# A change to a kernel

A Trainium2 kernel in Tile for eight cores. Each change is traced through the code before it is run; then its result is given, and at the end why.

## The inputs

From the reference program:

~~~python
D_MODEL = 1024
BATCH = 1
SEQ = 512
DEPTH = 2
N_META = 16
MLA_HEADS = 8
MLA_Q_RANK = 256
MLA_KV_RANK = 128
MLA_NOPE = 64
MLA_ROPE = 32
MLA_V = 64
ROPE_THETA = 10000.0
ATT_BLOCK = 128
DN_HEADS = 4
DN_DK = 128
DN_DV = 128
DN_CONV = 4
DN_CHUNK = 64
CV_CH = 512
CV_WIDTH = 31
D_FF = 2816
N_EXPERTS = 8
TOP_K = 2
D_FF_EXPERT = 1408
ALPHA = (2 * DEPTH) ** 0.25
BETA = (8 * DEPTH) ** -0.25
EPS = 1e-6
NEG_INF = -1e30
MLA_QK = MLA_NOPE + MLA_ROPE
DN_QKV = 2 * DN_HEADS * DN_DK + DN_HEADS * DN_DV
IN_SIZES = (MLA_Q_RANK, MLA_KV_RANK, MLA_ROPE, DN_QKV, DN_HEADS * DN_DV, DN_HEADS, DN_HEADS, CV_CH, CV_CH, D_MODEL, D_MODEL, D_MODEL)
IN_COLS = sum(IN_SIZES)
kernel_name = 'hybrid_gated_mla_deltanet_conformer_moe'
~~~

The reference program's inputs, by name, type and shape, before any split over the cores:

~~~text
x: bfloat16 [1, 512, 1024]
meta_tokens: bfloat16 [16, 1024]
w_in: bfloat16 [2, 1024, 6568]
mla_q_norm: bfloat16 [2, 256]
mla_w_uq: bfloat16 [2, 256, 768]
mla_kv_norm: bfloat16 [2, 128]
mla_w_ukv: bfloat16 [2, 128, 1024]
dn_conv_w: bfloat16 [2, 4, 1536]
dn_a_log: bfloat16 [2, 4]
dn_dt_bias: bfloat16 [2, 4]
dn_o_norm: bfloat16 [2, 128]
cv_dw_w: bfloat16 [2, 31, 512]
cv_dw_b: bfloat16 [2, 512]
cv_ln_g: bfloat16 [2, 512]
cv_ln_b: bfloat16 [2, 512]
w_br_mla: bfloat16 [2, 512, 1024]
w_br_dn: bfloat16 [2, 512, 1024]
w_br_cv: bfloat16 [2, 512, 1024]
w_mix_out: bfloat16 [2, 1024, 1024]
ln1_g: bfloat16 [2, 1024]
ln1_b: bfloat16 [2, 1024]
ln2_g: bfloat16 [2, 1024]
ln2_b: bfloat16 [2, 1024]
ffn_w_gate: bfloat16 [1, 1024, 2816]
ffn_w_up: bfloat16 [1, 1024, 2816]
ffn_w_down: bfloat16 [1, 2816, 1024]
moe_w_router: bfloat16 [1, 1024, 8]
moe_w_gate: bfloat16 [1, 8, 1024, 1408]
moe_w_up: bfloat16 [1, 8, 1024, 1408]
moe_w_down: bfloat16 [1, 8, 1408, 1024]
~~~

## The kernel

This version passes the check below. Parts that the changes do not touch are left out, as marked.

~~~python
import numpy as np
import ml_dtypes
import concourse.bass as bass
from concourse import mybir
BF = mybir.dt.bfloat16
HF = mybir.dt.float16
F32 = mybir.dt.float32
I32 = mybir.dt.int32
AF = mybir.ActivationFunctionType
OP = mybir.AluOpType
AX = mybir.AxisListType
G8 = [list(range(8))]
ALPHA = 4.0 ** 0.25
EPS = 1e-6
CORES = ("core_a", "core_b", "hbm")
O_Z, O_B, O_A, O_CA, O_CB, O_G = 1952, 2464, 2468, 2472, 2984, 3496
DBG = None
def input_shard_spec():
    return {
        "x": (None, CORES, None),
        "meta_tokens": (CORES, None),
        "mla_w_uq": (None, None, CORES),
        "mla_w_ukv": (None, None, CORES),
        "ffn_w_gate": (None, None, CORES),
        "ffn_w_up": (None, None, CORES),
        "moe_w_gate": (None, CORES, None, None),
        "moe_w_up": (None, CORES, None, None),
        "moe_w_down": (None, CORES, None, None),
    }
def _consts():
# ... lines 31 to 61 left out
    valid = np.concatenate([valid, np.broadcast_to(valid[:, 0:1], (2, 32, 5))], 1)
    return dict(
        cb=cb.reshape(128, -1), cm=cm.reshape(128, -1), cf=cf.reshape(128, -1), mt=mt.astype(np.float32),
        cs=cs.reshape(8 * 66, 32).astype(np.float32), eye=eye.astype(np.float32),
        valid=valid.reshape(256, 5).astype(np.float32),
    )
def kernel(tc, ins, outs):
    nc = tc.nc
    out = outs[0]
    V, S, P, T, Y = nc.vector, nc.scalar, nc.gpsimd, nc.tensor, nc.sync
    C = {k: nc.inline_tensor(v, name="c_" + k) for k, v in _consts().items()}
# ... lines 73 to 77 left out
    with es:
        cp = es.enter_context(tc.sbuf_pool(name="const", bufs=1))
        wp = es.enter_context(tc.sbuf_pool(name="wts", bufs=1))
        ap = es.enter_context(tc.sbuf_pool(name="act", bufs=1))
        pb = es.enter_context(tc.psum_pool(name="pb", bufs=2))
        ps = es.enter_context(tc.psum_pool(name="ps", bufs=2))
        pd = es.enter_context(tc.psum_pool(name="pd", bufs=2))
        def dn():
            return pd.tile([128, 512], F32, name="dn", tag="dn")
        def big():
            return pb.tile([128, 1024], F32, name="big", tag="big")
        def sm(dt=F32):
            return ps.tile([128, 512 if dt == F32 else 1024], dt, name="sm", tag="sm")
        def mm(o, l, r, st=True, sp=True):
            T.matmul(o, lhsT=l, rhs=r, start=st, stop=sp)
        def tap(name, a):
            if DBG == name:
                p, f = a.shape[0], a.free_size()
                P.dma_start(out=out[0, 0:p, 0:f], in_=a)
        cb = cp.tile([128, 8, 128], HF, name="cb")
        Y.dma_start(out=cb[:], in_=C["cb"][:, :].rearrange("p (a b) -> p a b", a=8))
        ident, ones, hb, sl, upi, b8, b32, b128 = [cb[:, i] for i in range(8)]
        cm_ = cp.tile([128, 3, 128], BF, name="cm")
        Y.dma_start(out=cm_[:], in_=C["cm"][:, :].rearrange("p (a b) -> p a b", a=3))
        identb, mneg, onesb = [cm_[:, i] for i in range(3)]
        cf = cp.tile([128, 4, 128], F32, name="cf")
        Y.dma_start(out=cf[:], in_=C["cf"][:, :].rearrange("p (a b) -> p a b", a=4))
        ut, msgn, onesf, idf = [cf[:, i] for i in range(4)]
        mt = cp.tile([128, 528], F32, name="mt")
        Y.dma_start(out=mt[:], in_=C["mt"][:, :])
        cst = cp.tile([66, 32], F32, name="cst")
        Y.dma_start(out=cst[:], in_=C["cs"][bass.ds(pid * 66, 66), :])
        hot = cp.tile([128, 8], F32, name="hot")
        Y.dma_start(out=hot[:], in_=C["eye"][bass.ds(pid, 1), :].rearrange("o (p f) -> (o p) f", f=8))
        valid = cp.tile([128, 5], F32, name="valid")
        Y.dma_start(out=valid[:], in_=C["valid"][bass.ds(pid % 2 * 128, 128), :])
        def bc(a, n, ax):
            a = a.unsqueeze(ax)
            sh = list(a.shape)
            sh[ax] = n
            return a.to_broadcast(sh)
        hres = ap.tile([128, 8, 66], F32, name="hres", tag="hres", bufs=2)
        x0 = ap.tile([66, 1024], BF, name="x0", tag="gR")
        Y.dma_start(out=x0[0:2, :], in_=ins["meta_tokens"][:, :])
        Y.dma_start(out=x0[2:66, :], in_=ins["x"][0])
        hown = ap.tile([128, 8, 66], HF, name="hown", tag="hown")
        for h in range(2):
            pt = sm(BF)
            for k in range(4):
                T.transpose(pt[:, k * 66:(k + 1) * 66], x0[:, (4 * h + k) * 128:(4 * h + k + 1) * 128], identb[0:66, 0:66])
            V.tensor_copy(hown[:, 4 * h:4 * h + 4, :], pt[:, 0:264].rearrange("p (k x) -> p k x", k=4))
            S.copy(hres[:, 4 * h:4 * h + 4, :], pt[:, 0:264].rearrange("p (k x) -> p k x", k=4))
        def gather(o, i):
            with tc.collective(replica_groups=G8, shared_outs=[o], sems=1) as cc:
                (r,) = cc.sems
                n = cc.remote_dma_broadcast_einops(o, i, remote_sem=r, repeat="R p f -> S p R f")
                cc.wait_inc(r, n, acquire=[o])
        def gather_tok(own, k, nm, pad=0):
            n0 = own.shape[2] - 64
            gx = ap.tile([128, k, pad + 528], HF, name=nm + "x", tag=nm + "x")
            if pad:
                P.memset(gx[:, :, 0:pad], 0.0)
            om = ap.tile([128, k, 2], HF, name=nm + "om")
            P.tensor_copy(om[:], own[:, :, 0:2])
            gr = ap.tile([128, 8, 2 * k], HF, name=nm + "r")
            xv = gx[:, :, pad + 16:pad + 528].rearrange("p k (r x) -> p k r x", r=8)
            with tc.collective(replica_groups=G8, shared_outs=[xv, gr[:]], sems=2) as cc:
                n = cc.remote_dma_broadcast_einops(xv, own[:, :, n0:n0 + 64], remote_sem=cc.sems[0], repeat="R p k x -> S p k R x")
                n2 = cc.remote_dma_broadcast_einops(gr[:], om[:].rearrange("p k x -> p (k x)"), remote_sem=cc.sems[1], repeat="R p f -> S p R f")
                cc.wait_inc(cc.sems[0], n, acquire=[xv])
                cc.wait_inc(cc.sems[1], n2, acquire=[gr[:]])
            P.tensor_copy(gx[:, :, pad:pad + 16].rearrange("p k (r x) -> p k r x", r=8), gr[:].rearrange("p r (k x) -> p k r x", k=k))
            return gx
        def load_params(l):
            pr = ap.tile([128, 128], BF, name="pr")
            P.memset(pr[:], 0.0)
            w = ins["dn_conv_w"]
            Y.dma_start(out=pr[0:4, :], in_=w[l][:, bass.ds(pid // 2 * 128, 128)])
            Y.dma_start(out=pr[4:8, :], in_=w[l][:, bass.ds(pid // 2 * 128 + 512, 128)])
            Y.dma_start(out=pr[8:12, :], in_=w[l][:, bass.ds(pid // 2 * 128 + 1024, 128)])
            cw = ins["cv_dw_w"]
            Y.dma_start(
                out=pr[12:27, :].rearrange("m (t c) -> m t c", t=2),
                in_=cw[l][0:30, bass.ds(pid * 64, 64)].rearrange("(m t) c -> m t c", t=2))
            Y.dma_start(out=pr[27:28, 0:64], in_=cw[l][30:31, bass.ds(pid * 64, 64)])
            Y.dma_start(out=pr[28:29, 0:64], in_=ins["cv_dw_b"][l:l + 1, bass.ds(pid * 64, 64)])
            Y.dma_start(out=pr[29:30, :], in_=ins["mla_kv_norm"][l:l + 1, :])
            Y.dma_start(out=pr[30:32, :], in_=ins["mla_q_norm"][l].rearrange("(a b) -> a b", a=2))
            Y.dma_start(out=pr[32:33, :], in_=ins["dn_o_norm"][l:l + 1, :])
            for i, n in enumerate(["cv_ln_g", "cv_ln_b"]):
                Y.dma_start(out=pr[33 + 4 * i:37 + 4 * i, :].rearrange("q (r p) -> q r p", r=8),
                            in_=ins[n][l].rearrange("(r q p) -> q r p", r=8, q=4))
            for i, n in enumerate(["ln1_g", "ln1_b", "ln2_g", "ln2_b"]):
                Y.dma_start(out=pr[41 + 8 * i:49 + 8 * i, :], in_=ins[n][l].rearrange("(a b) -> a b", a=8))
            pt = sm(BF)
            T.transpose(pt[:, 0:128], pr[:], identb)
            prt = cp.tile([128, 128], F32, name=f"prt{l}")
            V.tensor_copy(prt[:], pt[:, 0:128])
            prb = cp.tile([128, 128], HF, name=f"prb{l}")
            V.tensor_copy(prb[:], pt[:, 0:128])
            negA = cp.tile([128, 2], F32, name=f"negA{l}")
            alog = cp.tile([128, 2], BF, name="alog")
            Y.dma_start(out=alog[:, 0:1], in_=ins["dn_a_log"][l:l + 1, bass.ds(pid // 2, 1)].rearrange("a b -> (a b)").partition_broadcast(128))
            Y.dma_start(out=alog[:, 1:2], in_=ins["dn_dt_bias"][l:l + 1, bass.ds(pid // 2, 1)].rearrange("a b -> (a b)").partition_broadcast(128))
            S.activation(negA[:, 0:1], alog[:, 0:1], AF.Exp)
            V.tensor_scalar(negA[:, 0:1], negA[:, 0:1], -1.0, None, op0=OP.mult)
            V.tensor_copy(negA[:, 1:2], alog[:, 1:2])
            dg = {}
            for nm, pc in (("k", 4), ("q", 0), ("v", 8)):
                dg[nm] = cp.tile([128, 4, 128], HF, name="dg" + nm)
                for j in range(4):
                    V.tensor_scalar(dg[nm][:, j, :], ident, prt[:, pc + j:pc + j + 1], None, op0=OP.mult)
            wst = cp.tile([128, 16, 64], HF, name="wst")
            for o in (0, 64):
                V.scalar_tensor_tensor(wst[o:o + 64], bc(ident[o:o + 64, o:o + 64], 16, 1), 0.5, bc(prb[o:o + 64, 12:28], 64, 2), op0=OP.mult, op1=OP.mult)
            return prt, negA, dg, wst
        def load_mixer_weights(l):
            w = ins["w_in"][l]
            W = {}
            kp = "(k p) n -> p k n"
            W["a"] = wp.tile([128, 8, 416], BF, name="wa")
            for k in range(0, 8, 4):
                Y.dma_start(out=W["a"][:, k:k + 4], in_=w[k * 128:(k + 4) * 128, 0:416].rearrange(kp, p=128))
            W["ba"] = wp.tile([128, 8, 2], BF, name="wba")
            for nm, off in [("k", 928), ("q", 416), ("v", 1440), ("z", O_Z)]:
                W[nm] = wp.tile([128, 8, 128], BF, name="w" + nm)
                Y.dma_start(out=W[nm][:], in_=w[:, bass.ds(pid // 2 * 128 + off, 128)].rearrange(kp, p=128))
                if nm == "q":
                    Y.dma_start(out=W["ba"][:, :, 0:1], in_=w[:, bass.ds(pid // 2 + O_B, 1)].rearrange(kp, p=128))
                    Y.dma_start(out=W["ba"][:, :, 1:2], in_=w[:, bass.ds(pid // 2 + O_A, 1)].rearrange(kp, p=128))
            W["uq"] = wp.tile([128, 2, 128], BF, name="wuq")
            uq = ins["mla_w_uq"][l]
            Y.dma_start(out=W["uq"][:, :, 0:96], in_=uq.rearrange(kp, p=128))
            Y.dma_start(out=W["uq"][:, :, 96:112], in_=uq[:, 80:96].rearrange(kp, p=128))
            Y.dma_start(out=W["uq"][:, :, 112:128], in_=uq[:, 64:80].rearrange(kp, p=128))
            W["ukv"] = wp.tile([128, 128], BF, name="wukv")
            Y.dma_start(out=W["ukv"][:], in_=ins["mla_w_ukv"][l])
            W["cv"] = wp.tile([128, 8, 128], BF, name="wcv")
            Y.dma_start(out=W["cv"][:, :, 0:64], in_=w[:, bass.ds(pid * 64 + O_CA, 64)].rearrange(kp, p=128))
            Y.dma_start(out=W["cv"][:, :, 64:128], in_=w[:, bass.ds(pid * 64 + O_CB, 64)].rearrange(kp, p=128))
            W["g"] = wp.tile([128, 8, 3, 128], BF, name="wg")
            for b in range(3):
                Y.dma_start(out=W["g"][:, :, b, :], in_=w[:, bass.ds(pid * 128 + (O_G + b * 1024), 128)].rearrange(kp, p=128))
            return W
        def load_tail_weights(l):
            W = {}
            for n in ["cv", "mla", "dn"]:
                W[n] = wp.tile([128, 4, 1024], BF, name="wbr_" + n, tag="wbr_" + n)
                src = ins["w_br_" + n][l].rearrange("(q p) n -> q p n" if n == "dn" else "(r q p) n -> q r p n", q=4, **({} if n == "dn" else {"r": 8}))
                for q in range(4):
                    Y.dma_start(out=W[n][:, q, :], in_=src[q])
            W["mix"] = wp.tile([128, 8, 1024], BF, name="wmix", tag="wmix")
            src = ins["w_mix_out"][l].rearrange("(k p) n -> p k n", p=128)
            for k in range(8):
                Y.dma_start(out=W["mix"][:, k, :], in_=src[:, k, :])
            return W
        def rsq(src, n, nm, scale, eps=EPS):
            p = src.shape[0]
            x = ap.tile([p, n], F32, name="rx" + nm)
            y = ap.tile([p, n], F32, name="ry" + nm)
            a = ap.tile([p, n], F32, name="ra" + nm)
# ... lines 239 to 241 left out
            for _ in range(3):
                V.scalar_tensor_tensor(a[:], y[:], -0.5, y[:], op0=OP.mult, op1=OP.mult)
                V.tensor_tensor(a[:], a[:], x[:], op=OP.mult)
                V.scalar_tensor_tensor(y[:], a[:], 1.5, y[:], op0=OP.add, op1=OP.mult)
            return y[:]
        def send(rx, src, pat, **kw):
            with tc.collective(replica_groups=G8, shared_outs=[rx[:]], sems=1) as cc:
                i_ = cc.remote_dma_broadcast_einops(rx[:], src, remote_sem=cc.sems[0], rearrange=pat, **kw)
                cc.wait_inc(cc.sems[0], i_, acquire=[rx[:]])
        TOK = "R (q p) S x -> S (R p) q x"
        def c_path(hown, W, prt):
            c = sm()
            for k in range(8):
                mm(c[0:66, 0:416], hown[:, k, :], W["a"][:, k, :], k == 0, k == 7)
            ca = ap.tile([66, 416], F32, name="ca", tag="d_zg")
            V.tensor_copy(ca[:], c[0:66, 0:416])
            ss = ap.tile([66, 2], F32, name="ss")
            jk = ap.tile([66, 256], F32, name="jk", tag="d_Sg")
            S.activation(jk[:], c[0:66, 0:256], AF.Square, scale=1.0 / 16, accum_out=ss[:, 0:1])
            S.activation(jk[:, 0:128], c[0:66, 256:384], AF.Square, scale=128.0 ** -0.5, accum_out=ss[:, 1:2])
            cn = ap.tile([66, 512], HF, name="cn", tag="d_D")
            P.memset(cn[:, 384:448], 0.0)
            t1 = ap.tile([66, 4, 16], F32, name="ropet")
            k1, k2, co, si = ca[:, 384:400], ca[:, 400:416], cst[:, 0:16], cst[:, 16:32]
            P.tensor_tensor(t1[:, 0], k1, co, op=OP.mult)
            P.tensor_tensor(t1[:, 1], k2, si, op=OP.mult)
            P.tensor_tensor(t1[:, 2], k2, co, op=OP.mult)
            P.tensor_tensor(t1[:, 3], k1, si, op=OP.mult)
            for o in (448, 480):
                P.tensor_tensor(cn[:, o:o + 16], t1[:, 0], t1[:, 1], op=OP.subtract)
                P.tensor_tensor(cn[:, o + 16:o + 32], t1[:, 2], t1[:, 3], op=OP.add)
            rr = rsq(ss[:], 2, "c", 1.0)
            V.tensor_scalar(cn[:, 0:256], ca[:, 0:256], rr[:, 0:1], None, op0=OP.mult)
            V.tensor_scalar(cn[:, 256:384], ca[:, 256:384], rr[:, 1:2], None, op0=OP.mult)
            ct = sm(HF)
            for i in range(4):
                T.transpose(ct[:, i * 66:(i + 1) * 66], cn[:, i * 128:(i + 1) * 128], ident[0:66, 0:66])
            cgo = ap.tile([128, 4, 66], HF, name="cgo")
            for i, pc in ((0, 30), (1, 31), (2, 29)):
                S.mul(cgo[:, i, :], ct[:, i * 66:(i + 1) * 66], prt[:, pc:pc + 1])
            S.copy(cgo[:, 3, :], ct[:, 198:264])
            return gather_tok(cgo, 4, "cg")
        def mixer(l, hown, hx, W, PR):
            prt, negA, dgs, wst = PR
            nt, x0_ = (66, 2) if l == 0 else (64, 0)
            with tc.high_priority():
                cx = c_path(hown, W, prt)
            rx = {}
            for n in ("mla", "cv"):
                rx[n] = ap.tile([128, 4, nt], HF, name="rx_" + n)
            rx["dn"] = ap.tile([128, 8, nt], HF, name="rx_dn")
            rx["g"] = ap.tile([128, 8, 3, nt], HF, name="rx_g")
            def proj(w, meta=True):
                p = big()
                for k in range(8):
                    mm(p[:, 0:512], w(k), hx[:, k, 32:544], k == 0, k == 7)
                if meta:
                    for k in range(8):
                        mm(p[:, 512:528], w(k), hx[:, k, 16:32], k == 0, k == 7)
                return p
            def to_rm(fn, t, src):
                fn(t[:, :, x0_:x0_ + 64], src[:, 0:512].rearrange("p (r x) -> p r x", r=8))
                if l == 0:
                    fn(t[:, :, 0:2], src[:, 512:528].rearrange("p (r x) -> p r x", r=8))
            p = proj(lambda k: W["cv"][:, k, :])
            tb = ap.tile([64, 528], F32, name="tb", tag="tb")
            S.activation(tb[:], p[64:128, 0:528], AF.Tanh, scale=0.5)
            hc = ap.tile([128, 560], HF, name="hc")
            P.memset(hc[:, 0:30], 0.0)
            P.memset(hc[:, 540:560], 0.0)
            for o, b in ((0, 30), (64, 29)):
                V.scalar_tensor_tensor(hc[o:o + 64, b + 16:b + 528], tb[:, 0:512], 1.0, p[0:64, 0:512], op0=OP.add, op1=OP.mult)
                V.scalar_tensor_tensor(hc[o:o + 64, b:b + 16], tb[:, 512:528], 1.0, p[0:64, 512:528], op0=OP.add, op1=OP.mult)
            p = big()
            for m in range(16):
                mm(p[0:64, 0:512], wst[:, m, :], hc[:, 16 + 2 * m:16 + 2 * m + 512], m == 0, m == 15)
            if l == 0:
                for m in range(16):
                    mm(p[0:64, 512:528], wst[:, m, :], hc[:, 2 * m:2 * m + 16], m == 0, m == 15)
            cR = ap.tile([64, 8, nt], HF, name="cR", tag="cR")
            to_rm(lambda o, i: S.activation(o, i, AF.Identity, bias=prt[0:64, 28:29]), cR, p[0:64, :])
            send(rx["cv"], cR[:], TOK, sizes={"p": 16})
            cm, cx = cx[:, :, 0:16], cx[:, :, 16:528]
            p = big()
            for s in range(2):
                mm(p[:, 0:512], W["uq"][:, s, :], cx[:, s, :], s == 0, s == 1)
            for s in range(2):
                mm(p[:, 512:528], W["uq"][:, s, :], cm[:, s, :], s == 0, s == 1)
            qT = ap.tile([128, 528], HF, name="qT", tag="qT")
            V.tensor_tensor(qT[:], p[:, 0:528], mt[:], op=OP.mult)
            kT = ap.tile([128, 528], HF, name="kT", tag="kT")
            p = big()
            mm(p[0:64, 0:512], W["ukv"][:, 0:64], cx[:, 2, :])
            mm(p[0:64, 512:528], W["ukv"][:, 0:64], cm[:, 2, :])
            S.copy(kT[0:64, :], p[0:64, 0:528])
            P.tensor_copy(kT[64:128, 0:512], cx[64:128, 3, :])
            P.tensor_copy(kT[64:128, 512:528], cm[64:128, 3, :])
            p = sm()
            for cc in range(4):
                mm(p[:, cc * 64:(cc + 1) * 64], cx[:, 2, cc * 128:(cc + 1) * 128], W["ukv"][:, 64:128])
            mm(p[0:16, 256:320], cm[:, 2, :], W["ukv"][:, 64:128])
            vt = ap.tile([128, 5, 64], HF, name="vt")
            S.copy(vt[:, 0:4], p[:, 0:256].rearrange("p (c x) -> p c x", c=4))
            S.copy(vt[0:16, 4], p[0:16, 256:320])
            mR = ap.tile([64, 8, nt], HF, name="mR", tag="mR")
            for i in [3, 2, 1, 0] + ([4] if l == 0 else []):
# ... lines 348 to 357 left out
                st = ap.tile([128, 3], F32, name="st", bufs=2)
                V.reduce_max(st[0:nq, 0:1], p[0:nq, 496:512 + n], axis=AX.X, negate=True)
                pr = ap.tile([128, 528], HF, name="pr_", tag="pr_", bufs=2)
# ... lines 361 to 368 left out
                pts = ap.tile([128, 640], HF, name="pts", tag="pts", bufs=2)
# ... lines 370 to 381 left out
            gR = ap.tile([128, 3, 8, nt], HF, name="gR", tag="gR")
            for b in (2, 0, 1):
                p = proj(lambda k: W["g"][:, k, b, :], l == 0)
                tg = ap.tile([128, 528], F32, name="tg", tag="tg", bufs=2)
                m_ = 528 if l == 0 else 512
                S.activation(tg[:, 0:m_], p[:, 0:m_], AF.Tanh, scale=0.5)
                to_rm(lambda o, i: V.tensor_scalar(o, i, 0.5, 0.5, op0=OP.mult, op1=OP.add), gR[:, b], tg)
            send(rx["g"], gR[:], "R p g S x -> S p R g x")
            if l == 0:
                tap("mla", mR[:].rearrange("p r x -> p (r x)"))
                tap("cv", cR[:].rearrange("p r x -> p (r x)"))
            with tc.high_priority():
                deltanet(l, hx, W, prt, negA, dgs, rx["dn"], nt, x0_)
            return rx, nt
        def deltanet(l, hx, W, prt, negA, dgs, rxd, nt, x0_):
            n3 = 288
            def c3(t, n=96):
                return t[:, 0:3 * n].rearrange("p (c x) -> p c x", c=3)
            def dt(nm, n=96, p=96):
                return ap.tile([p, 3, n], HF, name="d_" + nm, tag="d_" + {"UT": "P2", "TT": "P2T", "G": "N32", "QT": "P4T"}.get(nm, nm))
            def proj(w):
                p = dn()
                for k in range(8):
                    mm(p[:, 0:n3], w[:, k, :], hx[:, k, bass.ds(hoff, n3)], k == 0, k == 7)
                return p
            def silu(p, nm):
                t = ap.tile([128, n3], F32, name="d_th", tag="d_th", bufs=2)
                S.activation(t[:], p[:, 0:n3], AF.Tanh, scale=0.5)
                s = ap.tile([128, n3], HF, name="d_s" + nm, tag="d_s" + ("k" if nm == "z" else nm))
                V.scalar_tensor_tensor(s[:], t[:], 1.0, p[:, 0:n3], op0=OP.add, op1=OP.mult)
                return s
            kqv = {}
            for nm in ("k", "q", "v"):
                p = proj(W[nm])
                ci = ap.tile([128, 4 + n3], HF, name="d_ci" + nm, tag="d_ci", bufs=2)
                P.memset(ci[:, 0:4], 0.0)
                V.tensor_copy(ci[:, 4:4 + n3], p[:, 0:n3])
                if nm == "k":
                    ba = sm()
                    for cc in range(3):
                        for k in range(8):
                            mm(ba[0:96, 2 * cc:2 * cc + 2], hx[:, k, bass.ds(hoff + 96 * cc, 96)], W["ba"][:, k, :], k == 0, k == 7)
                    bas = ap.tile([96, 3, 2], F32, name="d_bas")
                    S.copy(bas[:], ba[0:96, 0:6].rearrange("p (c t) -> p c t", c=3))
                p = dn()
                for j in range(4):
                    mm(p[:, 0:n3], dgs[nm][:, j, :], ci[:, 1 + j:1 + j + n3], j == 0, j == 3)
                kqv[nm] = silu(p, nm)
            sk, sq, sv = kqv["k"], kqv["q"], kqv["v"]
            vl = valid[0:96, 0:3]
            d1 = ap.tile([96, 8, 3], F32, name="d_1")
            beta, sp, g, gc, egc, be, kds, nb_ = [d1[:, i, :] for i in range(8)]
            S.activation(beta, bas[:, :, 0], AF.Tanh, scale=0.5)
            V.tensor_scalar(beta, beta, 0.5, 0.5, op0=OP.mult, op1=OP.add)
            V.tensor_tensor(beta, beta, vl, op=OP.mult)
            V.tensor_scalar(g, bas[:, :, 1], negA[0:96, 1:2], None, op0=OP.add)
            V.scalar_tensor_tensor(sp, g, -1.0, g, op0=OP.mult, op1=OP.max)
            S.activation(sp, sp, AF.Exp, scale=-1.0)
# ... lines 440 to 446 left out
            cd = ap.tile([128, 3], F32, name="d_cd")
# ... lines 448 to 452 left out
            V.tensor_scalar(nb_, beta, -1.0, None, op0=OP.mult)
            R = dn()
            for cc in range(3):
                mm(R[:, cc * 96:(cc + 1) * 96], g[:, cc:cc + 1].to_broadcast([96, 128]), ut[0:96, 0:96])
            EG = ap.tile([128, n3], F32, name="d_EG", tag="d_th", bufs=2)
            S.activation(EG[:], R[:, 0:n3], AF.Exp)
            D = ap.tile([96, 3, 96], F32, name="d_D", tag="d_D")
            for cc in range(3):
                V.scalar_tensor_tensor(D[:, cc, :], R[0:96, cc * 96:(cc + 1) * 96], gc[:, cc:cc + 1], msgn[0:96, 0:96], op0=OP.subtract, op1=OP.mult)
            gm = D
            S.activation(gm[:], D[:], AF.Exp, scale=-1.0)
            gmu = ap.tile([96, 3, 96], F32, name="d_gmu")
            P.tensor_tensor(gmu[:], gm[:], bc(upi[0:96, 0:96], 3, 1), op=OP.mult)
            gml = ap.tile([96, 3, 96], F32, name="d_gml", tag="d_gml")
            for cc in range(3):
                V.scalar_tensor_tensor(gml[:, cc, :], gm[:, cc, :], nb_[:, cc:cc + 1], sl[0:96, 0:96], op0=OP.mult, op1=OP.mult)
            sqs = []
            for s, nm in ((sk, "k"), (sq, "q")):
                t = ap.tile([128, n3], BF, name="d_q" + nm, tag="d_q" + nm)
                V.tensor_tensor(t[:], s[:], s[:], op=OP.mult)
                sqs.append(t)
            pn = sm()
            for i in range(2):
                for cc in range(3):
                    mm(pn[0:96, 3 * i + cc:3 * i + cc + 1], sqs[i][:, cc * 96:(cc + 1) * 96], onesb[:, 0:1])
            ssn = ap.tile([96, 6], F32, name="d_ssn")
# ... lines 479 to 481 left out
            kn = ap.tile([128, n3], HF, name="d_kn")
            qn = ap.tile([128, n3], HF, name="d_qn")
            for i, (s, o) in enumerate(((sk, kn), (sq, qn))):
                p = dn()
                for cc in range(3):
                    mm(p[:, cc * 96:(cc + 1) * 96], rn[:, 3 * i + cc:3 * i + cc + 1].to_broadcast([96, 128]), idf[0:96, 0:96])
                V.tensor_tensor(o[:], s[:], p[:, 0:n3], op=OP.mult)
            qd = ap.tile([128, n3], HF, name="d_qd")
            V.tensor_tensor(qd[:], qn[:], EG[:], op=OP.mult)
# ... lines 491 to 497 left out
            for cc in range(3):
                T.transpose(pt[0:96, cc * 128:(cc + 1) * 128], sv[:, cc * 96:(cc + 1) * 96], ident)
            for cc in range(3):
                V.tensor_scalar(vb[:, cc, :], pt[0:96, cc * 128:(cc + 1) * 128], beta[:, cc:cc + 1], 0.5, op0=OP.mult, op1=OP.mult)
            ident96 = ident[0:96, 0:96]
            def prod(pairs, m=96, n=96):
                p = dn()
                for cc in range(3):
                    for i, (a, b) in enumerate(pairs):
                        mm(p[0:m, cc * n:(cc + 1) * n], a if a is ident96 else a[:, cc, :], b[:, cc, :], i == 0, i == len(pairs) - 1)
                return c3(p[0:m, :], n)
            def ev(p, nm, eng, n=96, m=96):
                t = dt(nm, n, m)
                S.copy(t[:], p) if eng is S else V.tensor_copy(t[:], p)
                return t
            def msk(a, m, nm, e=V):
                t = dt(nm)
                e.tensor_tensor(t[:], a, bc(m[0:96, 0:96], 3, 1), op=OP.mult)
                return t
            k3, q3 = c3(kn), c3(qn)
            N = dt("N")
# ... lines 519 to 522 left out
            E, ET = msk(N[:], b8, "E"), msk(c3(pt[0:96, :]), b8, "ET")
            X, XT = dt("X"), dt("XT")
            V.tensor_tensor(X[:], E[:], bc(ident96, 3, 1), op=OP.add)
            V.tensor_tensor(XT[:], ET[:], bc(ident96, 3, 1), op=OP.add)
            N32, N96 = msk(N[:], b32, "N32", P), msk(N[:], b128, "N96", P)
            qkT = dt("qkT")
            V.tensor_tensor(qkT[:], prod([(k3, q3)]), gmu[:], op=OP.mult)
            P2, P2T = ev(prod([(ET, E)]), "P2", S), ev(prod([(E, ET)]), "P2T", V)
            Z = ev(prod([(ident96, X), (P2T, X)]), "Z", S)
            ZT = ev(prod([(ident96, XT), (P2, XT)]), "ZT", V)
            P4T = ev(prod([(P2, P2T)]), "P4T", S)
            X = ev(prod([(ident96, Z), (P4T, Z)]), "X", S)
            XT = ev(prod([(ident96, ZT), (Z, P4T)]), "XT", V)
            E, ET = ev(prod([(XT, N32)]), "E", S), ev(prod([(N32, XT)]), "ET", V)
            Z = ev(prod([(ident96, X), (ET, X)]), "Z", S)
            ZT = ev(prod([(ident96, XT), (X, ET)]), "ZT", V)
            E2T = ev(prod([(E, ET)]), "P4T", S)
            X = ev(prod([(ident96, Z), (E2T, Z)]), "X", S)
            XT = ev(prod([(ident96, ZT), (Z, E2T)]), "XT", V)
            E, ET = ev(prod([(XT, N96)]), "E", S), ev(prod([(N96, XT)]), "ET", V)
            UT = ev(prod([(ident96, ET), (E, ET)]), "UT", V)
            XT = ev(prod([(ident96, XT), (X, UT)]), "TT", V)
            ub = ev(prod([(XT, vb)], 96, 128), "ub", S, 128)
            w = ev(prod([(XT, kbe)], 96, 128), "w", V, 128)
            MT = dt("MT", 128, 128)
# ... lines 548 to 550 left out
            QT = dt("QT", 96, 128)
            V.tensor_tensor(QT[:], c3(qd), prod([(w, qkT)], 128, 96), op=OP.subtract)
            po = dn()
            sp_ = sm()
            mm(sp_[:, 0:128], kd[:, 0, :], ub[:, 0, :])
            mm(po[:, 0:96], ub[:, 0, :], qkT[:, 0, :], True, False)
            for cc in (1, 2):
                Sb = ap.tile([128, 128], HF, name="d_Sb", bufs=2)
# ... lines 559 to 561 left out
                mm(sp_[:, 0:128], MT[:, cc, :], Sb[:], False, True)
                mm(po[:, cc * 96:(cc + 1) * 96], Sb[:], QT[:, cc, :], False, False)
                mm(po[:, cc * 96:(cc + 1) * 96], ub[:, cc, :], qkT[:, cc, :], False, False)
            Sf = ap.tile([128, 128], HF, name="d_Sf")
            S.copy(Sf[:], sp_[:, 0:128])
            Sg = ap.tile([128, 8, 128], HF, name="d_Sg", tag="d_Sg")
            with tc.collective(replica_groups=G8, shared_outs=[Sg[:]], sems=1) as cc_:
                i_ = cc_.remote_dma_broadcast_einops(Sg[:], Sf[:], remote_sem=cc_.sems[0], repeat="R p f -> S p R f")
                cc_.wait_inc(cc_.sems[0], i_, acquire=[Sg[:]])
            m0, m1 = valid[:, 3:4], valid[:, 4:5]
            M0 = ap.tile([128, 128], HF, name="d_M0")
# ... lines 573 to 575 left out
            M1 = ap.tile([128, 128], HF, name="d_M1")
# ... lines 577 to 579 left out
            Gt = dt("G", 96, 128)
            V.tensor_scalar(Gt[:, 0, :], QT[:, 0, :], m1, None, op0=OP.mult)
            p = dn()
            mm(p[:, 0:96], M1[:], QT[:, 2, :])
            G2 = ap.tile([128, 96], HF, name="d_G2")
            V.tensor_copy(G2[:], p[:, 0:96])
            p = dn()
            mm(p[:, 0:96], M0[:], QT[:, 1, :])
            mm(p[:, 96:192], M0[:], G2[:])
            V.tensor_scalar(Gt[:, 1:3, :], p[:, 0:192].rearrange("p (c x) -> p c x", c=2), m1, None, op0=OP.mult)
            p = proj(W["z"])
            sz = silu(p, "z")
            zg = ap.tile([128, 3, n3], HF, name="d_zg", tag="d_zg")
            for i, m_ in ((0, m0), (1, m1)):
                V.tensor_scalar(zg[:, i, :], sz[:], prt[:, 32:33], m_, op0=OP.mult, op1=OP.mult)
            for cc in range(3):
                mm(po[:, cc * 96:(cc + 1) * 96], Sg[:, bass.ds(pair, 1), :].rearrange("p a b -> p (a b)"), Gt[:, cc, :], False, cc == 2)
            osq = ap.tile([128, n3], BF, name="d_osq", tag="d_qq")
            S.activation(osq[:], po[:, 0:n3], AF.Square)
            of = ap.tile([128, n3], F32, name="d_of", tag="d_D")
            V.tensor_copy(of[:], po[:, 0:n3])
            pn = sm()
            for cc in range(3):
# ... lines 603 to 605 left out
            for cc in range(3):
                mm(p[:, cc * 96:(cc + 1) * 96], ro[:, cc:cc + 1].to_broadcast([96, 128]), idf[0:96, 0:96])
            V.tensor_tensor(of[:], of[:], p[:, 0:n3], op=OP.mult)
            dR = ap.tile([128, 8, nt], HF, name="dR", tag="d_gml")
            for i in range(2):
                V.tensor_tensor(dR[:, 4 * i:4 * i + 4, x0_:x0_ + 64], of[:, 32:288].rearrange("p (r x) -> p r x", r=4),
                                zg[:, i, 32:288].rearrange("p (r x) -> p r x", r=4), op=OP.mult)
            if l == 0:
                V.tensor_tensor(dR[:, :, 0:2], of[:, 16:32].rearrange("p (r x) -> p r x", r=8), zg[:, 0, 16:32].rearrange("p (r x) -> p r x", r=8), op=OP.mult)
                tap("dn", dR[:].rearrange("p r x -> p (r x)"))
            send(rxd, dR[:], "R p S x -> S p R x")
        def ln_fm(xr, nt, gcol, bcol, prt, own_only=False):
            p = sm()
            for k in range(8):
                mm(p[:, 0:nt], onesf, xr[:, k, :], k == 0, k == 7)
            mu = ap.tile([128, 66], F32, name="lnmu")
            V.tensor_scalar(mu[:, 0:nt], p[:, 0:nt], 1.0 / 1024, None, op0=OP.mult)
            xc = ap.tile([128, 8, nt], F32, name="lnxc", tag="cgx")
            V.tensor_tensor(xc[:], xr, bc(mu[:, 0:nt], 8, 1), op=OP.subtract)
            sq = ap.tile([128, 8, nt], BF, name="lnsq", tag="pts", bufs=2)
            S.activation(sq[:], xc[:], AF.Square)
            p = sm()
            for k in range(8):
                mm(p[:, 0:nt], onesb, sq[:, k, :], k == 0, k == 7)
            rs = rsq(p[:, 0:nt], nt, "ln", 1.0 / 1024)
            V.tensor_tensor(xc[:], xc[:], bc(rs, 8, 1), op=OP.mult)
            V.tensor_tensor(xc[:], xc[:], bc(prt[:, gcol:gcol + 8], nt, 2), op=OP.mult)
            ho = ap.tile([128, 8, nt], HF, name="hown", tag="hown")
            V.tensor_tensor(ho[:], xc[:], bc(prt[:, bcol:bcol + 8], nt, 2), op=OP.add)
            if own_only:
                return ho, None
            hr = ap.tile([128, 8, nt], F32, name="hres", tag="hres", bufs=2)
            P.tensor_tensor(hr[:], xc[:], bc(prt[:, bcol:bcol + 8], nt, 2), op=OP.add)
            return ho, hr
        def m8(p, nt):
            return p[:].rearrange("p (m x) -> p m x", m=8)[:, :, 0:nt]
        def tail(l, rx, nt, hres, W, PR):
            prt = PR[0]
            def branch(b, n, src):
                p = big()
                for m in range(8):
                    for q in range(4):
                        mm(p[:, m * 128:m * 128 + nt], W[n][:, q, m * 128:(m + 1) * 128], src[:, q, :], q == 0, q == 3)
                t = ap.tile([128, 8, nt], F32, name=f"mg{b}", tag="tb" if b == 2 else "tg", bufs=1 if b == 2 else 2)
                V.tensor_tensor(t[:], m8(p, nt), rx["g"][:, :, b, :], op=OP.mult)
                return t
            cvt = rx["cv"]
            p = sm()
            for q in range(4):
                mm(p[:, 0:nt], ones, cvt[:, q, :], q == 0, q == 3)
            mu = ap.tile([128, 66], F32, name="lnmu")
            S.mul(mu[:, 0:nt], p[:, 0:nt], 1.0 / 512)
            xc = ap.tile([128, 4, nt], F32, name="cvxc", tag="pr_", bufs=2)
            V.tensor_tensor(xc[:], cvt[:], bc(mu[:, 0:nt], 4, 1), op=OP.subtract)
            sq = ap.tile([128, 4, nt], BF, name="cvsq", tag="pts", bufs=2)
            S.activation(sq[:], xc[:], AF.Square)
            p = sm()
            for q in range(4):
                mm(p[:, 0:nt], onesb, sq[:, q, :], q == 0, q == 3)
            rs = rsq(p[:, 0:nt], nt, "ln", 1.0 / 512)
            V.tensor_tensor(xc[:], xc[:], bc(rs, 4, 1), op=OP.mult)
            for q in range(4):
                V.tensor_scalar(xc[:, q, :], xc[:, q, :], prt[:, 33 + q:34 + q], prt[:, 37 + q:38 + q], op0=OP.mult, op1=OP.add)
            th = ap.tile([128, 4, nt], F32, name="cvth", tag="pr_", bufs=2)
            S.activation(th[:], xc[:], AF.Tanh, scale=0.5)
            V.tensor_scalar(th[:], th[:], 0.5, 0.5, op0=OP.mult, op1=OP.add)
            cvy = ap.tile([128, 4, nt], HF, name="cvy")
            V.tensor_tensor(cvy[:], th[:], xc[:], op=OP.mult)
            m2 = branch(2, "cv", cvy)
            m0 = branch(0, "mla", rx["mla"])
            V.tensor_tensor(m0[:], m0[:], m2[:], op=OP.add)
            dy = ap.tile([128, 4, nt], HF, name="dy")
            dv = rx["dn"][:].rearrange("p (h s) x -> p h s x", s=2)
            V.tensor_tensor(dy[:], dv[:, :, 0, :], dv[:, :, 1, :], op=OP.add)
            m1 = branch(1, "dn", dy)
            mb = ap.tile([128, 8, nt], HF, name="mb", tag="pts", bufs=2)
            V.tensor_tensor(mb[:], m0[:], m1[:], op=OP.add)
            p = big()
            for m in range(8):
                for k in range(8):
                    mm(p[:, m * 128:m * 128 + nt], W["mix"][:, k, m * 128:(m + 1) * 128], mb[:, k, :], k == 0, k == 7)
            xr = ap.tile([128, 8, nt], F32, name="xr", tag="gR")
            V.scalar_tensor_tensor(xr[:], hres, ALPHA, m8(p, nt), op0=OP.mult, op1=OP.add)
            return ln_fm(xr[:], nt, 41, 49, prt)
        PR0 = load_params(0)
        W = load_mixer_weights(0)
        hx = gather_tok(hown, 8, "h", 16)
        WT = load_tail_weights(0)
        wgu = wp.tile([128, 2, 8, 352], BF, name="wgu", tag="wgu")
        for i, n in enumerate(["ffn_w_gate", "ffn_w_up"]):
            Y.dma_start(out=wgu[:, i], in_=ins[n][0].rearrange("(k p) n -> p k n", p=128))
        wdn = wp.tile([128, 22, 1024], BF, name="wdn", tag="wdn")
        src = ins["ffn_w_down"][0].rearrange("(r q p) n -> q r p n", r=8, q=22)
        for q in range(22):
            Y.dma_start(out=wdn[:, q, :], in_=src[q])
        rx, nt = mixer(0, hown, hx, W, PR0)
        hown, hres = tail(0, rx, nt, hres[:], WT, PR0)
        tap("h1", hres[:].rearrange("p k x -> p (k x)"))
        hx = gather_tok(hown, 8, "h", 16)
        rh = ap.tile([128, 22, 66], HF, name="rh", tag="gR")
        hid = []
        for t in range(3):
            f = 128 if t < 2 else 96
            hp = []
            for i in range(2):
                p = big()
                for k in range(8):
                    mm(p[0:f, 0:512], wgu[:, i, k, t * 128:t * 128 + f], hx[:, k, 32:544], k == 0, k == 7)
                for k in range(8):
                    mm(p[0:f, 512:528], wgu[:, i, k, t * 128:t * 128 + f], hx[:, k, 16:32], k == 0, k == 7)
                hp.append(p)
            sg = ap.tile([128, 528], HF, name="sg", tag="cR")
            S.activation(sg[0:f], hp[0][0:f, 0:528], AF.Silu)
            hd = ap.tile([128, 8, 66], HF, name=f"hid{t}", tag=("qT", "kT", "mR")[t])
# ... lines 720 to 723 left out
            hid.append(hd)
        with tc.collective(replica_groups=G8, shared_outs=[rh[:]], sems=3) as cc:
            for t in range(3):
                nq = 8 if t < 2 else 6
                d = rh[:, 8 * t:8 * t + nq, :]
                i_ = cc.remote_dma_broadcast_einops(d, hid[t][0:16 * nq], remote_sem=cc.sems[t], rearrange="R (q p) S x -> S (R p) q x", sizes={"p": 16})
                cc.wait_inc(cc.sems[t], i_, acquire=[d])
        p = big()
        for m in range(8):
            for q in range(22):
                mm(p[:, m * 128:m * 128 + 66], wdn[:, q, m * 128:(m + 1) * 128], rh[:, q, :], q == 0, q == 21)
        xr = ap.tile([128, 8, 66], F32, name="xr", tag="gR")
        V.scalar_tensor_tensor(xr[:], hres[:], ALPHA, m8(p, 66), op0=OP.mult, op1=OP.add)
        hown, hres = ln_fm(xr[:], 66, 57, 65, PR0[0])
        tap("h2", hres[:].rearrange("p k x -> p (k x)"))
        PR1 = load_params(1)
        hx = gather_tok(hown, 8, "h", 16)
        W = load_mixer_weights(1)
        WT = load_tail_weights(1)
        wr = wp.tile([128, 8, 8], BF, name="wr")
        Y.dma_start(out=wr[:], in_=ins["moe_w_router"][0].rearrange("(k p) e -> p k e", p=128))
        wmg = wp.tile([128, 2, 8, 1408], BF, name="wmg", tag="wdn")
        for i, n in enumerate(["moe_w_gate", "moe_w_up"]):
            src = ins[n][0, 0].rearrange("(k p) n -> p k n", p=128)
            for k in range(0, 8, 2):
                Y.dma_start(out=wmg[:, i, k:k + 2], in_=src[:, k:k + 2])
        rx, nt = mixer(1, hown, hx, W, PR1)
        hown, hres = tail(1, rx, nt, hres[:, :, 2:66], WT, PR1)
        hx = ap.tile([128, 8, 544], HF, name="hx", tag="hx")
        xv = hx[:, :, 32:544].rearrange("p k (r x) -> p k r x", r=8)
        with tc.collective(replica_groups=G8, shared_outs=[xv], sems=1) as cc:
            n = cc.remote_dma_broadcast_einops(xv, hown[:], remote_sem=cc.sems[0], repeat="R p k x -> S p k R x")
            cc.wait_inc(cc.sems[0], n, acquire=[xv])
        wmd = []
        src = ins["moe_w_down"][0, 0].rearrange("(k p) n -> p k n", p=128)
        for k, n in ((0, "mla"), (4, "dn"), (8, "cv")):
            t = wp.tile([128, 4, 1024], BF, name=f"wmd{k}", tag="wbr_" + n)
            for k2 in range(k, min(k + 4, 11)):
                Y.dma_start(out=t[:, k2 - k], in_=src[:, k2])
                wmd.append(t[:, k2 - k])
        p = sm()
        for cc in range(4):
            for k in range(8):
                mm(p[:, cc * 8:cc * 8 + 8], hx[:, k, 32 + cc * 128:32 + (cc + 1) * 128], wr[:, k, :], k == 0, k == 7)
        lg = ap.tile([128, 4, 8], F32, name="lg")
        V.tensor_copy(lg[:], p[:, 0:32].rearrange("p (c e) -> p c e", c=4))
        rt = ap.tile([128, 4, 4], F32, name="rt")
        m1, m2, mine, gate = [rt[:, :, i] for i in range(4)]
        V.reduce_max(m1, lg[:], axis=AX.X)
        l2 = ap.tile([128, 4, 8], F32, name="l2")
# ... lines 774 to 778 left out
        r2 = ap.tile([128, 4, 4], F32, name="r2")
# ... lines 780 to 786 left out
        gt = ap.tile([128, 4], F32, name="gt")
# ... lines 788 to 791 left out
        gb = ap.tile([128, 512], F32, name="gb", tag="tb")
        V.tensor_copy(gb[:], p[:])
        hm = wp.tile([128, 11, 512], HF, name="hm", tag="wgu")
        for t in range(11):
            hp = []
            for i in range(2):
                p = big()
                for k in range(8):
                    mm(p[:, 0:512], wmg[:, i, k, t * 128:(t + 1) * 128], hx[:, k, 32:544], k == 0, k == 7)
                hp.append(p)
            sg = ap.tile([128, 528], F32, name="sgm", tag="tg", bufs=2)
# ... lines 803 to 805 left out
        yr = wp.tile([128, 2, 8, 512], HF, name="yr", tag="wmix")
        yp, ry = yr[:, 0], yr[:, 1].rearrange("p r (m x) -> p r m x", m=8)
        for m in range(8):
# ... lines 809 to 811 left out
            (V.tensor_copy if m % 2 else S.copy)(yp[:, m, :], p[:])
        with tc.collective(replica_groups=G8, shared_outs=[ry], sems=4) as cc:
            for j in range(4):
                d = ry[:, :, 2 * j:2 * j + 2, :]
# ... lines 816 to 821 left out
        xr = ap.tile([128, 8, 64], F32, name="xr", tag="gR")
# ... lines 823 to 827 left out
        yo = ap.tile([64, 1024], BF, name="yo", tag="gR")
        V.tensor_copy(yo[:], pt[0:64, :])
        yg = wp.tile([64, 8, 1024], BF, name="yg", tag="wdn")
# ... lines 831 to 835 left out
~~~

## The check

Each version is built for the chip and then run in the instruction-level simulator with its race detector on. The run must end, and the outputs must be finite and agree with the reference within bounds. A version can fail by a data race, a semaphore race, a deadlock, NaN or inf, wrong values, a read of memory that it has not written, or a refusal by the build. The simulator fills memory that was never written with NaN and refuses most reads of bytes that still belong to an earlier tile. Tile gives a tile its slot at its first write; tiles of one tag take their slots in the order in which the code first writes them, while other ready work may be reordered; a deadlock over slots is found when the kernel is built.

## Change 1, to the kernel above

~~~diff
--- before.py
+++ after.py
@@ -116,6 +116,17 @@
             sh = list(a.shape)
             sh[ax] = n
             return a.to_broadcast(sh)
+        ci = {nm: ap.tile([128, 292], HF, name="ci" + nm) for nm in "kqv"}
+        hc = ap.tile([128, 560], HF, name="hc")
+        hx = ap.tile([128, 8, 544], HF, name="hx")
+        cgx = ap.tile([128, 4, 528], HF, name="cgx")
+        cn = ap.tile([66, 512], HF, name="cn")
+        for t in ci.values():
+            V.memset(t[:, 0:4], 0.0)
+        V.memset(hc[:, 0:30], 0.0)
+        V.memset(hc[:, 540:560], 0.0)
+        V.memset(hx[:, :, 0:16], 0.0)
+        V.memset(cn[:, 384:448], 0.0)
         hres = ap.tile([128, 8, 66], F32, name="hres", tag="hres", bufs=2)
         x0 = ap.tile([66, 1024], BF, name="x0", tag="gR")
         Y.dma_start(out=x0[0:2, :], in_=ins["meta_tokens"][:, :])
@@ -132,11 +143,8 @@
                 (r,) = cc.sems
                 n = cc.remote_dma_broadcast_einops(o, i, remote_sem=r, repeat="R p f -> S p R f")
                 cc.wait_inc(r, n, acquire=[o])
-        def gather_tok(own, k, nm, pad=0):
+        def gather_tok(own, k, nm, gx, pad=0):
             n0 = own.shape[2] - 64
-            gx = ap.tile([128, k, pad + 528], HF, name=nm + "x", tag=nm + "x")
-            if pad:
-                P.memset(gx[:, :, 0:pad], 0.0)
             om = ap.tile([128, k, 2], HF, name=nm + "om")
             P.tensor_copy(om[:], own[:, :, 0:2])
             gr = ap.tile([128, 8, 2 * k], HF, name=nm + "r")
@@ -259,8 +267,6 @@
             jk = ap.tile([66, 256], F32, name="jk", tag="d_Sg")
             S.activation(jk[:], c[0:66, 0:256], AF.Square, scale=1.0 / 16, accum_out=ss[:, 0:1])
             S.activation(jk[:, 0:128], c[0:66, 256:384], AF.Square, scale=128.0 ** -0.5, accum_out=ss[:, 1:2])
-            cn = ap.tile([66, 512], HF, name="cn", tag="d_D")
-            P.memset(cn[:, 384:448], 0.0)
             t1 = ap.tile([66, 4, 16], F32, name="ropet")
             k1, k2, co, si = ca[:, 384:400], ca[:, 400:416], cst[:, 0:16], cst[:, 16:32]
             P.tensor_tensor(t1[:, 0], k1, co, op=OP.mult)
@@ -280,12 +286,11 @@
             for i, pc in ((0, 30), (1, 31), (2, 29)):
                 S.mul(cgo[:, i, :], ct[:, i * 66:(i + 1) * 66], prt[:, pc:pc + 1])
             S.copy(cgo[:, 3, :], ct[:, 198:264])
-            return gather_tok(cgo, 4, "cg")
+            return gather_tok(cgo, 4, "cg", cgx)
         def mixer(l, hown, hx, W, PR):
             prt, negA, dgs, wst = PR
             nt, x0_ = (66, 2) if l == 0 else (64, 0)
-            with tc.high_priority():
-                cx = c_path(hown, W, prt)
+            cx = c_path(hown, W, prt)
             rx = {}
             for n in ("mla", "cv"):
                 rx[n] = ap.tile([128, 4, nt], HF, name="rx_" + n)
@@ -306,9 +311,6 @@
             p = proj(lambda k: W["cv"][:, k, :])
             tb = ap.tile([64, 528], F32, name="tb", tag="tb")
             S.activation(tb[:], p[64:128, 0:528], AF.Tanh, scale=0.5)
-            hc = ap.tile([128, 560], HF, name="hc")
-            P.memset(hc[:, 0:30], 0.0)
-            P.memset(hc[:, 540:560], 0.0)
             for o, b in ((0, 30), (64, 29)):
                 V.scalar_tensor_tensor(hc[o:o + 64, b + 16:b + 528], tb[:, 0:512], 1.0, p[0:64, 0:512], op0=OP.add, op1=OP.mult)
                 V.scalar_tensor_tensor(hc[o:o + 64, b:b + 16], tb[:, 512:528], 1.0, p[0:64, 512:528], op0=OP.add, op1=OP.mult)
@@ -390,7 +392,7 @@
             if l == 0:
                 tap("mla", mR[:].rearrange("p r x -> p (r x)"))
                 tap("cv", cR[:].rearrange("p r x -> p (r x)"))
-            with tc.high_priority():
+            with tc.high_priority(300):
                 deltanet(l, hx, W, prt, negA, dgs, rx["dn"], nt, x0_)
             return rx, nt
         def deltanet(l, hx, W, prt, negA, dgs, rxd, nt, x0_):
@@ -413,9 +415,7 @@
             kqv = {}
             for nm in ("k", "q", "v"):
                 p = proj(W[nm])
-                ci = ap.tile([128, 4 + n3], HF, name="d_ci" + nm, tag="d_ci", bufs=2)
-                P.memset(ci[:, 0:4], 0.0)
-                V.tensor_copy(ci[:, 4:4 + n3], p[:, 0:n3])
+                V.tensor_copy(ci[nm][:, 4:4 + n3], p[:, 0:n3])
                 if nm == "k":
                     ba = sm()
                     for cc in range(3):
@@ -425,7 +425,7 @@
                     S.copy(bas[:], ba[0:96, 0:6].rearrange("p (c t) -> p c t", c=3))
                 p = dn()
                 for j in range(4):
-                    mm(p[:, 0:n3], dgs[nm][:, j, :], ci[:, 1 + j:1 + j + n3], j == 0, j == 3)
+                    mm(p[:, 0:n3], dgs[nm][:, j, :], ci[nm][:, 1 + j:1 + j + n3], j == 0, j == 3)
                 kqv[nm] = silu(p, nm)
             sk, sq, sv = kqv["k"], kqv["q"], kqv["v"]
             vl = valid[0:96, 0:3]
@@ -620,7 +620,7 @@
                 mm(p[:, 0:nt], onesf, xr[:, k, :], k == 0, k == 7)
             mu = ap.tile([128, 66], F32, name="lnmu")
             V.tensor_scalar(mu[:, 0:nt], p[:, 0:nt], 1.0 / 1024, None, op0=OP.mult)
-            xc = ap.tile([128, 8, nt], F32, name="lnxc", tag="cgx")
+            xc = ap.tile([128, 8, nt], F32, name="lnxc", tag="tb")
             V.tensor_tensor(xc[:], xr, bc(mu[:, 0:nt], 8, 1), op=OP.subtract)
             sq = ap.tile([128, 8, nt], BF, name="lnsq", tag="pts", bufs=2)
             S.activation(sq[:], xc[:], AF.Square)
@@ -689,7 +689,7 @@
             return ln_fm(xr[:], nt, 41, 49, prt)
         PR0 = load_params(0)
         W = load_mixer_weights(0)
-        hx = gather_tok(hown, 8, "h", 16)
+        gather_tok(hown, 8, "h", hx, 16)
         WT = load_tail_weights(0)
         wgu = wp.tile([128, 2, 8, 352], BF, name="wgu", tag="wgu")
         for i, n in enumerate(["ffn_w_gate", "ffn_w_up"]):
@@ -701,7 +701,7 @@
         rx, nt = mixer(0, hown, hx, W, PR0)
         hown, hres = tail(0, rx, nt, hres[:], WT, PR0)
         tap("h1", hres[:].rearrange("p k x -> p (k x)"))
-        hx = gather_tok(hown, 8, "h", 16)
+        gather_tok(hown, 8, "h", hx, 16)
         rh = ap.tile([128, 22, 66], HF, name="rh", tag="gR")
         hid = []
         for t in range(3):
@@ -737,7 +737,7 @@
         hown, hres = ln_fm(xr[:], 66, 57, 65, PR0[0])
         tap("h2", hres[:].rearrange("p k x -> p (k x)"))
         PR1 = load_params(1)
-        hx = gather_tok(hown, 8, "h", 16)
+        gather_tok(hown, 8, "h", hx, 16)
         W = load_mixer_weights(1)
         WT = load_tail_weights(1)
         wr = wp.tile([128, 8, 8], BF, name="wr")
@@ -749,7 +749,6 @@
                 Y.dma_start(out=wmg[:, i, k:k + 2], in_=src[:, k:k + 2])
         rx, nt = mixer(1, hown, hx, W, PR1)
         hown, hres = tail(1, rx, nt, hres[:, :, 2:66], WT, PR1)
-        hx = ap.tile([128, 8, 544], HF, name="hx", tag="hx")
         xv = hx[:, :, 32:544].rearrange("p k (r x) -> p k r x", r=8)
         with tc.collective(replica_groups=G8, shared_outs=[xv], sems=1) as cc:
             n = cc.remote_dma_broadcast_einops(xv, hown[:], remote_sem=cc.sems[0], repeat="R p k x -> S p k R x")
~~~

### Trace

1. The hunks, in diff order.
 - Top of kernel: seven single tiles in `ap`: `cik`, `ciq`, `civ` [128, 292] HF, `hc` [128, 560], `hx` [128, 8, 544], `cgx` [128, 4, 528], `cn` [66, 512]. VectorE memsets of their pads.
 - `gather_tok`: takes `gx` as an argument; its allocation and GpSimd memset go.
 - `c_path`: `cn` leaves tag `d_D`; its memset goes; `cgx` is passed in.
 - `mixer`: `c_path` loses `high_priority`; `hc` and its memsets go; deltanet runs under `tc.high_priority(300)`.
 - `deltanet`: `d_ci` (bufs=2) becomes `ci[nm]`.
 - `ln_fm`: `lnxc` moves from tag `cgx` to tag `tb`.
 - Three `gather_tok` calls reuse `hx`; the late `hx` allocation before the MoE goes.

2. Names. `ci`, `hc`, `cn` and `cgx` are no longer assigned in the printed parts of their functions, so they resolve to the enclosing kernel scope. `hx` enters `mixer` as a parameter and is never rebound. For tags, `dg[nm] = cp.tile([128, 4, 128], HF, name="dg" + nm)` gives three tiles live at once in a bufs=1 pool, so the name supplies the tag. Hence `cik`, `ciq` and `civ` are three separate slots.

3. Does every pad survive from layer 0 to layer 1?
 - `ci[nm]`: the only write is `[:, 4:292]`; the conv reads `1 + j` to `289 + j`, that is 1:289 to 4:292. Columns 0:4 stay zero.
 - `cn`: writes are 0:256, 256:384, and 448:464, 464:480, 480:496, 496:512. Columns 384:448 stay zero.
 - `hc`: partitions 0:64 get 46:558 and 30:46; partitions 64:128 get 45:557 and 29:45. Both layers write the same columns, because `proj` there keeps `meta=True`. The convolution reads up to 16 + 30 + 512 = 558. Column 557 of the upper half keeps its memset zero.
 - `hx`: 0:16 zero; 16:32 comes from `gr`, 32:544 from `xv`.
 Every byte read has a writer under the same name. The last use rewrites 32:544 and reads only 32:544.

4. `cgx` has no memset. Its first write is the collective on `xv` = columns 16:528, then the GpSimd copy fills 0:16. Readers use `cx[:, :, 0:16]` and `cx[:, :, 16:528]`, so nothing unwritten is read.

5. Can a peer write `hx` or `cgx` of layer 1 while this core still reads layer 0? `shared_outs=[xv, gr[:]]` names the destination, and the tile's access history now holds the earlier matmul readers directly, where formerly a slot release held them. `cc.wait_inc(cc.sems[0], n, acquire=[xv])` orders the later readers. The semaphores remain one per transfer. No wait was removed apart from those tied to the removed memsets and releases.

6. Tag `tb` (bufs=1) now carries, in code order: `tb`, `mg2`, `lnxc`, the FFN's `lnxc`, then layer 1's `tb`, `mg2`, `lnxc`, then `gb`, then the last `lnxc`. Is any still needed when the next one is first written? `tb` ends at the `hc` products, and `mg2` is read last by `V.tensor_tensor(m0[:], m0[:], m2[:], op=OP.add)`, before `mb`, the mix matmuls and `ln_fm`. `lnxc` ends at `ho` and `hr`. No cycle over slots arises. The size is unchanged: 8 * 66 * 4 = 2112 bytes equals 528 * 4.

7. Priorities. Moving `c_path` to normal priority and deltanet to 300 alters the order of ready work only. The `sm`, `dn`, `d_zg` and `d_Sg` tiles are first written in code order within each tag, and `c_path` comes before deltanet in code. Nothing held by deltanet is awaited by earlier code.

8. New operands. The memsets are VectorE writes to SBUF at even element offsets in a 2-byte type; these are legal, and no PSUM is involved.

9. Space. The growth is small, yet the pools look full, so the bytes per partition are added (each tile rounded up to 32).
 - `const`: cb 2048, cm 768, cf 2048, mt 2112, cst 128, hot 32, valid 32, prt 1024, prb 512, negA 64, alog 32, dg 3072, wst 2048 = 13920.
 - `wts`: wa 6656, wba 32, k/q/v/z 8192, wuq 512, wukv 256, wcv 2048, wg 6144, wbr 24576, wmix 16384, wgu 11264, wdn 45056, wr 128 = 121248.
 - `act`, new persistent tiles: ci 3 * 608 = 1824, hc 1120, hx 8704, cgx 4224, cn 1024 = 16896.
 - `act`, shared path: hres 4224, gR 3168, hown 1056, om and gr tiles 448, pr 256, visible rsq tiles 960, d_zg 1728, ss 32, d_Sg 2048, ropet 256, cgo 544, rx 5312, tb 2112, cR/qT/kT/mR 4224, vt 640, st 64, pr_ 2112, pts 2560, tg 4224 = 35968.
 - `act`, deltanet: d_th 2304, s tiles 1728, bas 32, d_1 96, cd 32, D/gmu/gml 3456, qk/qq 1152, ssn 32, kn/qn/qd 1728, thirteen `dt` tags of 576 = 7488, ub/w/MT 2304, Sb/Sf/M0/M1/G2 1472 = 21824.
 - `act`, rest: lnmu 288, cvy and dy 1088, lg/rt/l2/r2/gt 416 = 1792.
 Act sum: 16896 + 35968 + 21824 + 1792 = 76480. With the other pools: 76480 + 121248 + 13920 = 211648.

10. Not in that sum are `vb`, `kbe` and `kd`, whose allocations lie in left-out lines 491 to 497. Their uses fix the shapes: `prod([(XT, vb)], 96, 128)`, `prod([(XT, kbe)], 96, 128)` and `mm(sp_[:, 0:128], kd[:, 0, :], ub[:, 0, :])` each need [96, 3, 128], 768 bytes at two bytes per element. All three are live together; 3 * 768 = 2304 if each has its own tag. The printed map in `dt` shares only `UT`, `TT`, `G` and `QT`, so separate tags are the likely reading, though not shown. Two unseen deltanet `rsq` scratch sets would add about 192.

11. The Trainium skill's SBUF page gives 224 KiB active per partition less 16 KiB of descriptor scratch, about 208 KiB, i.e. 212992 bytes. After the change: 211648 + 2304 + 192 = 214144, which is 1152 over. Does the same sum admit the passing version? It had `d_ci` at 2 * 608 = 1216 instead of 1824, and `cn` inside `d_D` (1024 within 1152): 608 + 1024 = 1632 less, or 212512. That fits with 480 bytes to spare. Moving `lnxc` off `cgx` saves nothing, since `cgx` was already sized by 4 * 528 * 2 = 4224. So 1632 bytes of growth meet about 480 bytes of room.

12. Weighing. Data flow, pads, slot order and collectives all close. The one fault that remains is space: two reused regions became private, in a pool that the sum puts nearly full. It rests on the hidden `vb`, `kbe` and `kd` having their own tags; sharing at least 1152 bytes' worth would remove it. Being met at build, it would precede anything else. The forecast is a refusal for lack of SBUF. If it does fit, the riskiest access is the reused `hx` under remote writes, which `shared_outs=[xv, gr[:]]` closes.

Verdict before the run: the build refuses it (chance of passing: 42 in 100).

### Result

The version was refused by the build.

~~~text
ValueError: Not enough space for pool "act" with 77.125 kb per partition, max_allocated=0 in MemoryType.SB. There was 75.84375 kb per partition left
Pool allocated at kernel.py:89
~~~

## Trying a fix

Steps 9 to 11 found it. Pool `act` needs 77.125 kb, 78976 bytes, against 75.84375 kb, 77664 left: 1312 over, inside the 1632 bytes of growth from `ciq`, `cik`, `civ` and `cn`. Sharing slots for `cgo`, `cvy` and `dy` returns 3 * 544 while keeping every private pad.

~~~diff
--- before.py
+++ after.py
@@ -283,5 +283,5 @@
             for i in range(4):
                 T.transpose(ct[:, i * 66:(i + 1) * 66], cn[:, i * 128:(i + 1) * 128], ident[0:66, 0:66])
-            cgo = ap.tile([128, 4, 66], HF, name="cgo")
+            cgo = ap.tile([128, 4, 66], HF, name="cgo", tag="kT")
             for i, pc in ((0, 30), (1, 31), (2, 29)):
                 S.mul(cgo[:, i, :], ct[:, i * 66:(i + 1) * 66], prt[:, pc:pc + 1])
@@ -670,10 +670,10 @@
             S.activation(th[:], xc[:], AF.Tanh, scale=0.5)
             V.tensor_scalar(th[:], th[:], 0.5, 0.5, op0=OP.mult, op1=OP.add)
-            cvy = ap.tile([128, 4, nt], HF, name="cvy")
+            cvy = ap.tile([128, 4, nt], HF, name="cvy", tag="cR")
             V.tensor_tensor(cvy[:], th[:], xc[:], op=OP.mult)
             m2 = branch(2, "cv", cvy)
             m0 = branch(0, "mla", rx["mla"])
             V.tensor_tensor(m0[:], m0[:], m2[:], op=OP.add)
-            dy = ap.tile([128, 4, nt], HF, name="dy")
+            dy = ap.tile([128, 4, nt], HF, name="dy", tag="qT")
             dv = rx["dn"][:].rearrange("p (h s) x -> p h s x", s=2)
             V.tensor_tensor(dy[:], dv[:, :, 0, :], dv[:, :, 1, :], op=OP.add)
~~~

The pool falls to 77344 bytes, 320 under the room, since each moved tile fits a 1056-byte slot. In code order the slots hold `cgo`, `kT`, `hid1`; `cR`, `cvy`, `sg`; `qT`, `dy`, `hid0`, and each earlier tile is finished with before the next. The new release waits point only to earlier code. What stays open is a second fault the build refusal hid, such as the reused `hx` under remote writes or the altered priorities. Chance of passing: 77 in 100.

The patched version passed the check.

The run confirms that the patched version fits and passes; it was not run on a chip. The patch cures the fault and keeps every hunk. It gives up some overlap: `kT` now waits for the sends of `cgo`, `cvy` for that of `cR`, `dy` for the reads of `qT`, which likely end in left-out lines. No tile was moved alone. Letting `v` reuse `cik` (608) and keeping private only `cn`'s last 128 columns (768) would also cover it.

## Why change 1 failed

Pool `act` is placed after `const` and `wts`, and the sum of its slots, each padded, must fit in what they leave; the message compares exactly those two sizes. Before the change, `tag="d_ci", bufs=2` held three tiles in two slots, and `tag="d_D"` let `cn` lie inside a slot that `D` needed anyway. The earlier pool was 77344 bytes.

On a chip. The build refuses this version, so no program exists and nothing reaches a chip.

The trace in hindsight. The forecast was right; steps 9 to 11 decided it. Their act total, 76480 + 2304 + 192 = 78976, equals 77.125 kb exactly. Step 10 guessed at left-out lines for `vb`, `kbe`, `kd` and the `rsq` scratch; that exact match supports its total.

Step 11 is false in "which is 1152 over": the message gives 1312. Also false are "That fits with 480 bytes to spare" and "about 480 bytes of room": the room was 320. Its 212992 less 135168 leaves 77824, against the message's 77664; the printed code does not show where the 160 bytes go. Step 12's "at least 1152 bytes' worth" should be 1312. The growth of 1632 recounts correctly, and the patched version gives back that same amount.

To carry over. When a change gives tiles their own slots in place of a shared tag, add up every pool's bytes per partition with padding, and compare the growth with the room left in the passing version.
